# A change to a kernel

A Trainium2 kernel in raw Bass. Each change is traced through the code before it is run; then its result is given, and at the end why.

## The inputs

From the reference program:

~~~python
D_MODEL = 1024
BATCH = 1
SEQ = 256
DEPTH = 2
N_A_LAYERS = DEPTH // 2
N_B_LAYERS = DEPTH - N_A_LAYERS
PLE_DIM = 256
DN_ALPHA = (2.0 * DEPTH) ** 0.25
DN_BETA = (8.0 * DEPTH) ** -0.25
NORM_EPS = 1e-5
ML_HEADS = 8
ML_QK_DIM = D_MODEL // (2 * ML_HEADS)
ML_V_DIM = D_MODEL // ML_HEADS
ML_CHUNK = 64
ML_Q_END = ML_HEADS * ML_QK_DIM
ML_K_END = 2 * ML_HEADS * ML_QK_DIM
ML_V_END = ML_K_END + ML_HEADS * ML_V_DIM
ML_I_END = ML_V_END + ML_HEADS
ML_F_END = ML_I_END + ML_HEADS
ML_IN_COLS = ML_F_END + D_MODEL
MLA_HEADS = 8
MLA_NOPE_DIM = 128
MLA_ROPE_DIM = 64
MLA_V_DIM = 128
MLA_KV_RANK = 256
MLA_Q_RANK = 384
ROPE_THETA = 10000.0
ATTN_BLOCK = 128
PEER_HEADS = 8
PEER_N_KEYS = 128
PEER_N_EXPERTS = PEER_N_KEYS * PEER_N_KEYS
PEER_KEY_DIM = 256
PEER_HALF = PEER_KEY_DIM // 2
PEER_TOPK = 16
PEER_BLOCK = 128
DEPTH_2 = 1
RET_HEADS = 4
RET_QK_DIM = 128
RET_V_DIM = 256
RET_CHUNK = 128
RET_QK_W = RET_HEADS * RET_QK_DIM
RET_V_W = RET_HEADS * RET_V_DIM
def setup_inputs(seed=0):
    out = dict(first_inputs(seed))
    for name, value in second_inputs(seed + 1).items():
        if name != "x":
            out[name + "_2"] = value
    return out
def setup_inputs(seed=0):
    import zlib
    import numpy as np
    out = dict(_drawn_inputs(seed))
    spreads = {}
    factors = {'kv_norm_g': 4.924, 'b_q_norm_g': 6.532, 'na_rel_bias_2': 8.0, 'ffn2_post_norm_2': 3.654}
    for name, (base, spread) in spreads.items():
        noise = np.random.default_rng([zlib.crc32(name.encode()), seed]).standard_normal(out[name].shape)
        drawn = base * np.exp(spread * noise) if base else spread * noise
        out[name] = __import__('jax').numpy.asarray(drawn.astype(out[name].dtype))
    for name, factor in factors.items():
        out[name] = (out[name] * factor).astype(out[name].dtype)
    return out
~~~

## The kernel

This version passes the check below. Parts that the changes do not touch are left out, as marked.

~~~python
from contextlib import ExitStack
import numpy as np
import concourse.bass as bass
from concourse import mybir
P = 128
D = 1024
T = 256
TB = T // P
KC = D // P
RING = 4
BODY = 8
F32 = mybir.dt.float32
# ... lines 13 to 21 left out
DN_ALPHA = (2.0 * LAYERS) ** 0.25
# ... lines 23 to 32 left out
GATE_ROWS = [slice(0, H8), slice(32, 32 + H8)]
GATE_WIDTH = 32 + H8
KV_RANK, ROPE, Q_RANK = 256, 64, 384
LATENTS = KV_RANK + ROPE + Q_RANK
MLA_SCALE = (128 + 64) ** -0.5
TOPK = 16
# ... lines 39 to 47 stand in the diff
NA_SCALE = 64 ** -0.5
FF_TILES = 2816 // P
PEER_TILES = [("wq", 16), ("keys", 2), ("u", EXPERT_TILES), ("ple_proj", 2), ("v", EXPERT_TILES), ("ple_gate", 8)]
# ... lines 51 to 68 left out
    out, at = {}, 0
# ... lines 70 to 85 left out
        out += [((name, "out", h - 1), 1)] if h else []
        out += [((name, "probs", h), 1)]
    return out + [((name, "out", H8 - 1), 1)]
# ... lines 89 to 102 stand in the diff
    [("gates", 1), ("a_qk", 8), ("gate_cols", 1)]
    + attention_order("ml", ["decay", "scores"], ["out"])
    + turn("ml_out") + turn("ln0_0") + peer_slots(0) + turn("ln0_1") + turn("x1")
# ... lines 106 to 113 left out
SPLIT_STAGES = {"a_qk", "a_v", "a_og", "a_out", "b_out", "wq0", "u0", "v0", "ple_gate0", "kv_q_down", "wq1", "u1", "v1", "ple_gate1", "ffn1_in", "ffn1_out",
# ... lines 115 to 117 left out
TILE_NAMES = [name for name, n in STREAM for _ in range(n)]
TURNED_STAGES = ("a_out", "wq0", "ple_gate0", "kv_q_down", "wq1", "ple_gate1", "ffn1_in", "rqk", "ret_out", "mix_out",
                 "ffn2_in")
# ... lines 121 to 127 stand in the diff
        for j in range(n if name in SPLIT_STAGES else 0):
            k = int(low_on_pool(name, j))
            done[k] += 1
# ... lines 131 to 133 left out
SLOT = starts(SLOT_ORDER)
SECOND = starts([(name, n - (FIRST_GROUP if name in ("u0", "u1") else 0)) for name, n in STREAM
                 if name in ("wq0", "u0", "wq1", "u1", "ffn1_in", "nqk", "ffn2_in")])
# ... lines 137 to 140 left out
def program(nc, a, out):
    with ExitStack() as ctx:
        def sbuf(name, shape, dt=F32):
            return ctx.enter_context(nc.sbuf_tensor(name, shape, dt))
        def sem(name):
            return ctx.enter_context(nc.semaphore(name))
# ... lines 147 to 149 left out
        big = sbuf("big", [P, EXPERT_TILES * T])
        X = sbuf("X", [P, TB, D])
# ... lines 152 to 155 left out
        SC = sbuf("SC", [P, 4096])
        tops = sbuf("tops", [P, 1024])
        ident = sbuf("ident", [P, P])
        iota = sbuf("iota", [P, P])
# ... lines 160 to 166 left out
        def shaped(v, *shape):
            if len(shape) == 1:
                return v
            names = "abcd"[:len(shape)]
            return v.rearrange(f"p ({' '.join(names)}) -> p {' '.join(names)}",
                               **{k: s for k, s in zip(names, shape)})
        def buf(at, *shape):
            return shaped(big[:, at:at + int(np.prod(shape))], *shape)
        BK = 2048
        acc = ps[:, 0:4, :]
        def acc_rows(tb):
            return ps[:, 2 * tb:2 * tb + 2, :].rearrange("p a b -> p (a b)")
# ... lines 179 to 193 stand in the diff
        latent_diag = shaped(tops[:, 0:512], TB, 2, P)
        TV = shaped(tops[:, 0:512], TB, 2 * H8, TOPK)
        TI = shaped(tops[:, 512:1024].bitcast(U32), TB, 2 * H8, TOPK)
        TIf = shaped(ps[:, 1, :], TB, 2 * H8, TOPK)
        firsts = shaped(ps[:, 2, :], TB, 2 * H8, TOPK)
        FI = shaped(SC[:, 2048:2304].bitcast(U32), TB, H8, TOPK)
        halves = [SC[:, 2304 + k * T:2304 + (k + 1) * T].bitcast(U32) for k in range(2)]
        HL = shaped(ps[:, 0, :], 2, TB, H8, TOPK)
        FV = shaped(SC[:, 3328:3584], TB, H8, TOPK)
        route_index = [shaped(tops[:, k * T:(k + 1) * T], TB, H8, TOPK) for k in range(2)]
# ... lines 204 to 219 left out
        staged = sem("staged")
        x_hi_ready = sem("x_hi_ready")
        xt_split = sem("xt_split")
# ... lines 223 to 229 stand in the diff
        slot_moved = [sem(f"slot_moved{i}") for i in range(4)]
        acc_full = sem("acc_full")
        acc_moved = sem("acc_moved")
# ... lines 233 to 242 left out
        rows_in = sem("rows_in")
# ... lines 244 to 266 left out
        probs_ready = sem("probs_ready")
        logits_ready = sem("logits_ready")
        routes_ready = sem("routes_ready")
# ... lines 270 to 278 stand in the diff
        inner_step = sem("inner_step")
        decay_wanted = sem("decay_wanted")
        stored = sem("stored")
        def tile_here(pe, i, turns=0):
# ... lines 283 to 289 left out
        def part_free(eng, i, turns=0):
# ... lines 291 to 295 left out
        def used(name):
            return slice(0, LATENTS if name == "kv_q_down" else D)
        def take_high(act, name, j, turns=0):
# ... lines 299 to 302 left out
        def low_here(eng, n, turns=0):
            on, count = LOW[n]
            eng.wait_ge(tiles_low[on], turns * BODY + count)
        def take_low(eng, name, j, turns=0):
# ... lines 307 to 309 left out
            eng.tensor_tensor(part(w_lo, i)[:, at], tile(i)[:, at], part(w_hi, i)[:, at], ALU.subtract
                              ).then_inc(tiles_low[LOW[n][0]], 1)
        def slot_free(pe, s, turns=0):
            if s >= 4:
                pe.wait_ge(slot_moved[s % 4], turns + s // 4)
        def slot_here(eng, s, turns=0):
            eng.wait_ge(slot_full[s % 4], turns + s // 4 + 1)
        def moved(eng, s, n=1):
            for k in range(max(s, s + n - 4), s + n):
                eng.wait_ge(slot_moved[k % 4], k // 4 + 1)
        def full(ins, s):
            return ins.then_inc(slot_full[s % 4], 1)
        def free(ins, s):
            return ins.then_inc(slot_moved[s % 4], 1)
# ... lines 324 to 330 left out
        def head_rows(h):
            return slice(64 * (h % 2), 64 * (h % 2) + 64)
        class Steps:
            def __init__(self, eng, s):
                self.eng, self.sem, self.n = eng, s, 0
            def __call__(self, ins):
                ins.then_inc(self.sem, 1)
                self.n += 1
            def wait(self):
                self.eng.wait_ge(self.sem, self.n)
# ... lines 341 to 414 left out
        CONSTS = [(ident[:], "ident"), (iota[:], "iota"), (ml_sel[0:H8], "ml_sel"), (ml_mask, "ml_mask"),
# ... lines 416 to 419 left out
        def _(sp):
# ... lines 421 to 429 left out
            def stream(name, w):
                n, j = w.shape[0], 0
                if n >= 3 * BODY:
                    for j in range(BODY):
                        load(name, w, j)
                    looped = LOOPED_U if name in ("u0", "u1") else n - n % BODY
                    with sp.Fori(1, looped // BODY, 1) as turns:
# ... lines 437 to 446 left out
            for tb in range(TB):
                for f in range(2):
                    at = slice(512 * f, 512 * f + 512)
# ... lines 450 to 453 left out
        def _(pool):
# ... lines 455 to 459 left out
            def load_rows(k, wait=None):
                if k:
                    pool.wait_ge(rows_used, k)
                if wait:
                    pool.wait_ge(*wait)
# ... lines 465 to 471 stand in the diff
                for j in range(BODY):
                    take_low(pool, name, j)
                with pool.Fori(1, LOOPED_U // BODY, 1) as turns:
                    for j in range(BODY):
                        take_low(pool, name, j, turns)
# ... lines 477 to 494 stand in the diff
                for f in range(2):
                    at = slice(512 * f, 512 * f + 512)
# ... lines 497 to 499 left out
            def sum_first(name, total, addend):
                n = SUM_TURNS.index(name)
                pool.wait_ge(products_here, 3 * n + 1)
                for f in range(2):
                    at = slice(512 * f, 512 * f + 512)
# ... lines 505 to 508 left out
            for layer in range(LAYERS):
# ... lines 510 to 512 left out
                load_rows(2 * layer + 1, (tiles_gated, tiles_with_gates(layer, EXPERT_TILES - 1)))
# ... lines 514 to 525 left out
            for dst, name in ((ret_cos, "ret_cos"), (ret_sin, "ret_sin"), (na_colmask, "na_colmask"),
                              (ret_logit, "ret_logit"), (ret_up, "ret_up"), (ret_down, "ret_down")):
                src = a[name] if name != "ret_logit" else a[name].to_broadcast([P, 2 * RET_H])
# ... lines 529 to 538 left out
        def _(pe):
# ... lines 540 to 564 left out
            def first_tall(name, s, turn):
# ... lines 566 to 575 left out
                for k in range(KC):
                    if k % 2 == 0:
                        moved(pe, SLOT[f"turn_{turn}"] + k // 2)
# ... lines 579 to 637 left out
            def split_to_acc(name, width=D, per_tile=1, turn=None):
                for k in range(0, KC, per_tile):
                    if turn and k % 2 == 0:
                        moved(pe, SLOT[f"turn_{turn}"] + k // 2)
# ... lines 642 to 660 left out
            def turn_normed(name):
                n, first = LN_TURNS.index(name), SLOT[f"turn_{name}"]
                pe.wait_ge(rows_in, 16 * sum(ROW_SETS[:n + 1]))
                for q in range(4):
                    slot_free(pe, first + q)
                    for c in range(2):
                        nc.tensor.matmul(bank(first + q)[:, c * T:(c + 1) * T].rearrange("p (a b) -> p a b", a=TB),
                                         rows[:, 1, (2 * q + c) * P:(2 * q + c + 1) * P],
                                         ident[:, None, :].to_broadcast([P, TB, P]), start=(c == 0), stop=False)
# ... lines 670 to 722 left out
            def tokens(src):
# ... lines 724 to 727 left out
            s = SLOT["gates"]
# ... lines 729 to 761 left out
            moved(pe, SLOT["a_qk"], 8)
            ml_first(0)
            for h in range(H8):
# ... lines 765 to 767 left out
                moved(pe, SLOT[("ml", "scores", h)])
# ... lines 769 to 780 left out
            def peer(layer):
# ... lines 782 to 785 left out
                for half in range(2):
                    moved(pe, SLOT[f"wq{layer}"], 8 * half + 8)
# ... lines 788 to 797 left out
                                if tb == 0 and g == 0 and j == 0:
                                    begins_tile(mm)
                            full(mm, s)
# ... lines 801 to 807 stand in the diff
                for k, src in enumerate((route_index[0], FV, route_index[1])):
                    for tb in range(TB):
                        at = T * (k // 2) + tb * P
                        mm = nc.tensor.transpose(routes[:, k % 2, at:at + P], src[:, tb].rearrange("p h k -> p (h k)"),
                                                 ident[:])
                mm.then_inc(routes_here, 1)
# ... lines 814 to 829 stand in the diff
                for n in range(4):
                    s = SLOT[f"ple_proj{layer}"] + n
                    slot_free(pe, s)
                    tb, at = n // 2, 512 * (n % 2)
                    for c in range(2):
                        mm = nc.tensor.matmul(bank(s), pT[:, c, tb * P:(tb + 1) * P],
# ... lines 836 to 840 left out
                def down(j, turns=0):
                    pe.wait_ge(staged, turns * BODY + (EXPERT_TILES * layer + j + 1))
                    split_wide(f"v{layer}", j, (x_hi, x_lo), j % BODY, j == 0, j == EXPERT_TILES - 1, turns)
                for j in range(BODY):
                    down(j)
                with pe.Fori(1, EXPERT_TILES // BODY - 1, 1) as turns:
                    for j in range(BODY, 2 * BODY):
                        down(j, turns - 1)
                for j in range(EXPERT_TILES - BODY, EXPERT_TILES):
# ... lines 850 to 886 left out
            to_acc("uq_rope", lambda k, tb: latT[:, 2 + k, tb * P:(tb + 1) * P], 3, width=512,
                   here=lambda k: moved(pe, SLOT["latents"] + 1 + k // 2))
            moved(pe, SLOT["latents"])
# ... lines 890 to 919 left out
            moved(pe, SLOT["up_k"], 4)
            moved(pe, SLOT["rope"], 3)
            moved(pe, SLOT["uq_nope"])
# ... lines 923 to 925 left out
            moved(pe, SLOT["uq_nope"], 4)
            def b_out_of(h, blocks=None):
                moved(pe, SLOT[("mla", "out", h)])
                split_wide("b_out", h, (x_hi, x_lo), h, h == 0, h == H8 - 1, blocks=blocks)
            for h in range(H8):
# ... lines 931 to 941 left out
                moved(pe, s)
# ... lines 943 to 953 left out
            def ffn(n, turn):
# ... lines 955 to 958 left out
                with pe.Fori(1, 2 * FF_TILES // BODY, 1) as turns:
# ... lines 960 to 983 left out
            def na_out(h):
                moved(pe, SLOT[("na", "probs", h)])
# ... lines 986 to 991 left out
            moved(pe, SLOT["nqk"], 8)
# ... lines 993 to 1018 left out
            moved(pe, SLOT["turn_rqk"], 4)
            acc_gone(pe, "rv")
            ret_scores(0)
            for h in range(RET_H):
# ... lines 1023 to 1026 left out
                moved(pe, SLOT[("ret", "scores", h)])
# ... lines 1028 to 1035 left out
            moved(pe, SLOT[("na", "out", H8 - 1)])
# ... lines 1037 to 1046 left out
        def _(act):
            step = Steps(act, act_step)
            sqrts = [0]
            S = nc.scalar
# ... lines 1051 to 1058 left out
            def rms_root(src, at):
# ... lines 1060 to 1062 left out
                S.activation(col[:, 1, at:at + 1], col[:, 2, at:at + 1], ACT.Sqrt, scale=1.0 / D, bias=eps[:, 0:1]
                             ).then_inc(sqrt_done, 1)
            def roots_by_block(name):
                n = LN_TURNS.index(name)
                act.wait_ge(mean_ready, n + 1)
                for f in range(2):
                    at = slice(512 * f, 512 * f + 512)
                    S.activation(X[:, 0, at], X[:, 0, at], ACT.Identity, bias=col[:, 2, 0:1]).then_inc(first_centred, 1)
                    square_roots(1, f)
            def turned(name, dst, gain=None):
                for q in range(2):
# ... lines 1074 to 1077 left out
                    else:
                        for c in range(2):
                            k = 2 * q + c
                            ins = S.mul(dst[:, k, :], bank(s)[:, c * T:(c + 1) * T], cols[:, gain + k:gain + k + 1])
                            if c == 0:
                                step(ins)
                        free(ins, s)
            def turned_parts(name, gain=None):
                for q in range(4):
                    s = SLOT[f"turn_{name}"] + q
                    slot_here(act, s)
                    if gain is None:
                        ins = S.copy(x_hi[:, 2 * q:2 * q + 2, :].rearrange("p a b -> p (a b)"), bank(s))
                    else:
                        for c in range(2):
                            k = 2 * q + c
                            ins = S.mul(x_hi[:, k, :], bank(s)[:, c * T:(c + 1) * T], cols[:, gain + k:gain + k + 1])
                    ins.then_inc(x_hi_ready, 1)
# ... lines 1096 to 1136 left out
            def log_sigmoid_part(dst, src, tmp):
                step(S.activation(tmp, src, ACT.Abs))
                step.wait()
                step(S.activation(tmp, tmp, ACT.Exp, scale=-1.0))
                step.wait()
                return S.activation(dst, tmp, ACT.Ln, bias=1.0)
# ... lines 1143 to 1151 left out
            S.activation(ml_rows[0:H8, 9, :], ml_rows[0:H8, 8, :], ACT.Exp, scale=-1.0).then_inc(floor_ready, 1)
# ... lines 1153 to 1157 left out
            def ml_decay(h):
                s = SLOT[("ml", "decay", h)]
                slot_here(act, s)
                if h >= 2:
                    moved(act, SLOT[("ml", "scores", h - 2)])
                step(S.activation(ml_w[:, h % 2, 0:T], bank(s)[:, 0:T], ACT.Exp, scale=-1.0,
                                  bias=gate_cols[:, 0, h:h + 1]))
                step.wait()
                ins = S.activation(ml_w[:, h % 2, T:T + P], bank(s)[:, T:T + P], ACT.Exp, scale=-1.0,
                                   bias=gate_cols[:, 1, h:h + 1])
                free(ins, s)
# ... lines 1169 to 1185 left out
            def peer(layer):
# ... lines 1187 to 1189 left out
                for half in range(2):
                    for tb in range(TB):
                        for g in range(2):
# ... lines 1193 to 1195 left out
                            free(S.copy(SC[:, at:at + 512], bank(s)), s)
                def experts(j, turns=0):
                    s = u_slot(layer, j)
                    slot_here(act, s, turns * 2)
                    free(S.activation(expert_rows(j, turns), bank(s)[:, 0:T], ACT.Gelu), s)
                def second_of(j):
                    if j >= FIRST_GROUP + 4:
                        act.wait_ge(gelus_done, gelus_before(j - 3))
                    take_second(f"u{layer}", j - FIRST_GROUP, u_slot(layer, j))
                def gelus_before(j):
                    return (EXPERT_TILES - FIRST_GROUP) * layer + j - FIRST_GROUP
                def experts_with_gates(j):
                    done, total = gated_before(j), seconds[:, (SECOND[f"u{layer}"] + j - FIRST_GROUP) % 4]
                    moved(act, u_slot(layer, j))
                    if done < T:
                        ins = S.activation(expert_rows(j, 0)[:, done:T], total[:, done:T], ACT.Gelu)
                        if not done:
                            ins.then_inc(gelus_done, 1)
# ... lines 1214 to 1217 left out
                        S.activation(gelu_of(j)[:, 0:done], total[:, 0:done], ACT.Gelu).then_inc(gelus_done, 1)
                        act.wait_ge(gelus_done, gelus_before(j + 1))
                        act.sem_inc(gelu_ready, 1)
# ... lines 1221 to 1262 stand in the diff
                    experts_with_gates(j)
                def stage(j, turns=0):
                    act.wait_ge(tiles_begun, turns * BODY + (TILE[f"v{layer}"] + j - BODY + 2))
                    S.copy(x_hi[:, j % BODY, :], expert_rows(j, turns)).then_inc(staged_hi, 1)
                act.wait_ge(tiles_gated, tiles_with_gates(layer, EXPERT_TILES - 2))
                stage(0)
                stage(1)
                with act.Fori(0, EXPERT_TILES // BODY - 1, 1) as turns:
# ... lines 1271 to 1273 left out
                act.wait_ge(tiles_gated, tiles_with_gates(layer, EXPERT_TILES - 1))
                for j in range(EXPERT_TILES - BODY + 1, EXPERT_TILES):
                    take_high(act, f"v{layer}", j)
                    if j + 1 < EXPERT_TILES:
                        stage(j + 1)
                    n = j - (EXPERT_TILES - BODY + 2)
# ... lines 1280 to 1306 left out
            for tb in range(TB):
                act.wait_ge(latents_here, tb + 1)
                for k, (lo, hi) in enumerate(((0, KV_RANK), (KV_RANK + ROPE, LATENTS))):
                    step.wait()
                    step(S.activation(sq_junk[:, 0:hi - lo], latent[:, tb, lo:hi], ACT.Square, scale=(hi - lo) ** -0.5,
                                      accum_out=col[:, 2, 2 * tb + k:2 * tb + k + 1]))
                step.wait()
                S.activation(col[:, 1, 2 * tb:2 * tb + 2], col[:, 2, 2 * tb:2 * tb + 2], ACT.Sqrt, bias=eps[:, 1:2]
                             ).then_inc(sqrt_done, 1)
            for q, parts in ((1, ((2, GAIN_Q), (3, GAIN_Q + 1))), (2, ((4, GAIN_Q + 2),)),
# ... lines 1317 to 1319 left out
                for c, (k, gain) in enumerate(parts):
                    ins = S.mul(latT[:, k, :], bank(s)[:, c * T:(c + 1) * T], cols[:, gain:gain + 1])
                    if c + 1 < len(parts):
                        step(ins)
                free(ins, s)
            for tb in range(TB):
                acc_here(act, "uq_rope", tb)
                ins = S.copy(q_rope[:, tb].rearrange("p a h c -> p h a c"),
                             acc_rows(tb)[:, 0:512].rearrange("p (h a c) -> p h a c", h=H8, a=2))
                ins.then_inc(acc_moved, 1)
# ... lines 1330 to 1339 left out
            def exponents(name, n, h, dst, parts, scale):
                act.wait_ge(maxima_ready, n + h + 1)
                for tb, (lo, hi) in enumerate(parts):
                    src = bank(SLOT[(name, "scores", h)]) if name == "mla" else na_s[:, h % 2]
                    step(S.activation(dst[:, h % 2, lo:hi], src[:, lo:hi], ACT.Exp, scale=scale,
                                      bias=col[:, 2 + h % 2, 8 + tb:9 + tb],
# ... lines 1346 to 1367 left out
            def ffn(n):
# ... lines 1369 to 1382 left out
                with act.Fori(1, looped, 1) as turns:
# ... lines 1384 to 1475 left out
        def _(dve):
# ... lines 1477 to 1479 left out
            def tt(out, x, y, op):
                step(V.tensor_tensor(out, x, y, op))
# ... lines 1482 to 1486 left out
            def wait():
                step.wait()
            def by_halves(op):
                for f in range(2):
                    for tb in range(TB):
                        op(tb, slice(512 * f, 512 * f + 512))
# ... lines 1493 to 1502 left out
            def turned(name, dst, gain=None):
                for q in range(2, 4):
# ... lines 1505 to 1508 left out
                    else:
                        for c in range(2):
                            k = 2 * q + c
                            ins = V.tensor_scalar(dst[:, k, :], bank(s)[:, c * T:(c + 1) * T],
                                                  cols[:, gain + k:gain + k + 1], None, ALU.mult)
                            if c == 0:
                                step(ins)
                        free(ins, s)
            def turned_parts(name, gain=None):
                low_parts(name, 0, 4, gain)
            def low_parts(name, first, last, gain=None):
                for q in range(first, last):
                    s = SLOT[f"turn_{name}"] + q
                    dve.wait_ge(x_hi_ready, 4 * PART_TURNS.index(name) + q + 2)
                    if gain is None:
                        c = slice(2 * q, 2 * q + 2)
                        ins = V.tensor_tensor(x_lo[:, c, :], bank(s).rearrange("p (a b) -> p a b", a=2),
                                              x_hi[:, c, :], ALU.subtract)
                    else:
                        for c in range(2):
                            k = 2 * q + c
                            ins = V.scalar_tensor_tensor(out=x_lo[:, k, :], in0=bank(s)[:, c * T:(c + 1) * T],
                                                         scalar=cols[:, gain + k:gain + k + 1], in1=x_hi[:, k, :],
                                                         op0=ALU.mult, op1=ALU.subtract)
                    free(ins, s)
# ... lines 1534 to 1549 left out
            def rows_here():
                counts["rows"] += 1
                dve.wait_ge(rows_in, 16 * sum(ROW_SETS[:counts["rows"]]))
# ... lines 1553 to 1562 left out
            def layer_norm(name, turn):
                for tb, total in enumerate((X[:, 0, :], acc_rows(1))):
                    acc_here(dve, name, tb)
                    ins = V.scalar_tensor_tensor(out=total, in0=X[:, tb, :], scalar=DN_ALPHA, in1=acc_rows(tb),
                                                 op0=ALU.mult, op1=ALU.add)
                    if tb == 0:
                        ins.then_inc(acc_moved, 1)
                        acc_moved_up_to(name, 0)
                    else:
                        step(ins)
# ... lines 1573 to 1585 left out
                for f in range(2):
                    at = slice(512 * f, 512 * f + 512)
                    V.scalar_tensor_tensor(out=X[:, 1, at], in0=total[:, at], scalar=mv[:, 1, 0:1],
                                           in1=rows[:, 0, at], op0=ALU.subtract, op1=ALU.mult).then_inc(turn_ready, 1)
# ... lines 1590 to 1621 left out
            def post_norm(name, weight, halves=False):
                for tb in range(TB):
# ... lines 1624 to 1626 left out
                    for f in range(2 if halves else 1):
                        at = slice(512 * f, 512 * f + 512) if halves else slice(0, D)
# ... lines 1629 to 1638 left out
            V.tensor_tensor(x_lo[:], XT, x_hi[:], ALU.subtract).then_inc(xt_split, 1)
            lows("a_qk", 0, 2)
            s = SLOT["gates"]
# ... lines 1642 to 1654 left out
            tt(R(4), R(4), R(2), ALU.subtract)
# ... lines 1656 to 1659 left out
            tt(R(6), R(0), R(5), ALU.subtract)
# ... lines 1661 to 1664 left out
            tt(R(8), R(5), R(7), ALU.add)
# ... lines 1666 to 1675 left out
            def weighted_scores(h):
                s = SLOT[("ml", "scores", h)]
                slot_here(dve, s)
                moved(dve, SLOT[("ml", "decay", h)])
# ... lines 1680 to 1683 left out
            def head_stats(h):
                moved(dve, SLOT[("ml", "out", h)])
# ... lines 1686 to 1691 left out
                for tb in range(TB):
                    ts(ml_hn[:, tb, h * P:(h + 1) * P], ml_raw[:, tb, h, 0:P], mv[:, H8 * tb + h, 0:1], None,
                       ALU.subtract)
# ... lines 1695 to 1703 left out
            tt(c16(3), c16(2), gate_cols[:, 2:4, :], ALU.max)
# ... lines 1705 to 1707 left out
            tt(col[:, 3, :], col[:, 2, :], col[:, 2, :], ALU.mult)
            wait()
            tt(col[:, 4, :], col[:, 3, :], mv[:, :, 1], ALU.mult)
# ... lines 1711 to 1713 left out
            tt(col[:, 5, :], col[:, 1, :], col[:, 2, :], ALU.mult)
# ... lines 1715 to 1739 left out
            def routing(layer):
                for tb in range(TB):
                    top16([SC[:, tb * 2048 + j * P:tb * 2048 + (j + 1) * P] for j in range(16)],
# ... lines 1743 to 1748 left out
                c = shaped(SC[:, 0:2048], H8, TOPK, TOPK)
                for tb in range(TB):
                    tt(c, v(firsts, tb)[:, :, 0, :, None].to_broadcast([P, H8, TOPK, TOPK]),
                       v(TV, tb)[:, :, 1, None, :].to_broadcast([P, H8, TOPK, TOPK]), ALU.add)
# ... lines 1753 to 1763 left out
                tt(fv, fv, top[:, :, None].to_broadcast([P, 16, TOPK]), ALU.subtract)
# ... lines 1765 to 1768 left out
                for tb in range(TB):
                    for k in range(2):
                        lists = TIf[:, tb].rearrange("p (h c) k -> p h c k", c=2)
                        tt(c, HL[:, k, tb, :, :, None].to_broadcast([P, H8, TOPK, TOPK]),
                           iota[:, None, None, 0:TOPK].to_broadcast([P, H8, TOPK, TOPK]), ALU.is_equal)
                        wait()
                        tt(c, c, lists[:, :, k, None, :].to_broadcast([P, H8, TOPK, TOPK]), ALU.mult)
# ... lines 1776 to 1779 left out
            def gates_from_exps(layer):
# ... lines 1781 to 1786 left out
                tt(fv, fv, col[:, 3, 0:16, None].to_broadcast([P, 16, TOPK]), ALU.mult)
                wait()
                dve.sem_inc(routes_ready, 1)
            def peer(layer):
                turned_parts(f"ln{layer}_0")
                lows_and_sums(f"wq{layer}", 1, 16, peer_q, lambda tb: scaled_rows(f"ln{layer}_0", tb))
                moved(dve, SLOT[f"scores{layer}"], 8)
# ... lines 1794 to 1814 stand in the diff
                def sum_of(j):
                    add_second(f"u{layer}", j - FIRST_GROUP, u_slot(layer, j),
                               seconds[:, (SECOND[f"u{layer}"] + j - FIRST_GROUP) % 4])
                def gate_tile(j):
                    done, k = gated_before(j), tiles_with_gates(layer, j)
                    dve.wait_ge(gelu_ready, k)
# ... lines 1821 to 1835 stand in the diff
                for j in range(EXPERT_TILES - 2, EXPERT_TILES):
                    sum_of(j)
                    gate_tile(j)
                def stage(j, turns=0):
                    dve.wait_ge(staged_hi, turns * BODY + (EXPERT_TILES * layer + j + 1))
                    V.tensor_tensor(x_lo[:, j % BODY, :], expert_rows(j, turns), x_hi[:, j % BODY, :],
                                    ALU.subtract).then_inc(staged, 1)
                stage(0)
                stage(1)
                with dve.Fori(0, EXPERT_TILES // BODY - 1, 1) as turns:
# ... lines 1846 to 1848 left out
                for j in range(EXPERT_TILES - BODY + 1, EXPERT_TILES):
                    take_low(dve, f"v{layer}", j)
                    if j + 1 < EXPERT_TILES:
# ... lines 1852 to 1857 left out
                else:
                    for tb in range(TB):
                        dve.wait_ge(sigmoids_here, TB + tb + 1)
                        tt(ple_sig[:, tb, :], acc_rows(tb), ple_side[:, tb, :], ALU.mult)
# ... lines 1862 to 1867 left out
            tt(X[:, 1, :], X[:, 1, :], ple_sig[:, 1, :], ALU.add)
# ... lines 1869 to 1880 left out
            ts(turns_[:], turns_[:], ROUND, None, ALU.subtract)
# ... lines 1882 to 1896 left out
            def rotate(o1, o2, x1, x2, cos, sin, tmp, pause=lambda n: None):
                wait()
                tt(o1, x1, cos, ALU.mult)
                tt(tmp, x2, sin, ALU.mult)
                tt(o2, x1, sin, ALU.mult)
                pause(0)
                wait()
                tt(o1, o1, tmp, ALU.subtract)
                pause(1)
                wait()
                tt(tmp, x2, cos, ALU.mult)
                pause(2)
                wait()
                tt(o2, o2, tmp, ALU.add)
# ... lines 1911 to 1915 left out
            def latent_roots(tb):
                counts["sqrt"] += 1
                dve.wait_ge(sqrt_done, counts["sqrt"])
                at = slice(2 * tb, 2 * tb + 2)
# ... lines 1920 to 1937 left out
            for tb in range(TB):
                bc = lambda v: v[:, None, :].to_broadcast([P, H8, 32])
# ... lines 1940 to 1944 left out
            def maxima(h, src, parts, scale):
# ... lines 1946 to 1948 left out
                ts(col[:, 2 + h % 2, 8:10], col[:, 2 + h % 2, 10:12], -scale, None, ALU.mult)
# ... lines 1950 to 1972 left out
            for h in range(H8):
# ... lines 1974 to 1981 left out
                free(V.tensor_tensor(x_lo[:, h, :], bank(s)[:, 0:T], x_hi[:, h, :], ALU.subtract), s)
            layer_norm("b_out", "ln1_0")
            peer(1)
            def ffn(n):
                base, looped = SLOT[f"ffn{n}"], 2 * FF_TILES // BODY
                def product(j, turns=0):
                    at = slice(j, j + 1) if isinstance(turns, int) else ds(turns * 4 + j, 1)
# ... lines 1989 to 1997 left out
                    V.tensor_tensor(act_lo[:, at, :], inner, act_hi[:, at, :], ALU.subtract).then_inc(inner_step, 1)
# ... lines 1999 to 2007 left out
                with dve.Fori(1, looped, 1) as turns:
# ... lines 2009 to 2024 left out
            for tb in range(TB):
                v = na_bias[:, tb].rearrange("p h r c -> p (h r) c")
                tt(v, v, na_colmask[:, None, :].to_broadcast([P, 32, 64]), ALU.add)
                lows("rqk", 5 + 2 * tb, min(7 + 2 * tb, 8))
            wait()
            tt(ret_lg[:, 3, :], ret_lg[:, 2, :], ret_lg[:, 1, :], ALU.subtract)
            lows("rv", 0, 2)
            acc_gone(dve, "rqk")
            for tb in range(TB):
                bc = lambda v: v[:, None, :].to_broadcast([P, 2 * RET_H, 64])
# ... lines 2035 to 2057 left out
            def na_low(h):
                s = SLOT[("na", "out", h)]
                dve.wait_ge(na_out_hi, h + 1)
                free(V.tensor_tensor(na_lo[head_rows(h), h // 2, :], bank(s)[head_rows(h), 0:T],
                                     na_hi[head_rows(h), h // 2, :], ALU.subtract), s)
# ... lines 2063 to 2137 left out
def constants():
# ... lines 2139 to 2148 left out
    return {
        "ident": np.eye(P, dtype=f),
        "iota": np.tile(np.arange(P, dtype=f), (P, 1)),
# ... lines 2152 to 2160 left out
def layout(i):
    w, wmix = i["a_w_in"][0], i["w_mix_in_2"][0]
    gate_w = np.zeros((D, GATE_WIDTH), w.dtype)
    for g, at in enumerate(GATE_ROWS):
        gate_w[:, at] = w[:, 2048 + g * H8:2048 + (g + 1) * H8]
    kv_up, uq = i["kv_w_up"].reshape(KV_RANK, H8, 2 * P), i["b_w_uq"][0].reshape(Q_RANK, H8, P + ROPE)
    at = np.clip(np.arange(64)[None, :] - np.arange(64)[:, None] + 15, 0, 30)
# ... lines 2168 to 2194 left out
    for l in range(LAYERS):
# ... lines 2196 to 2199 left out
        m[f"u{l}"] = np.ascontiguousarray(
            i["peer_u"][l].reshape(EXPERT_TILES, P, KC, P).transpose(0, 3, 2, 1)).reshape(EXPERT_TILES, P, D)
        m[f"v{l}"] = i["peer_v"][l].reshape(EXPERT_TILES, P, D)
# ... lines 2203 to 2220 left out
~~~

## The check

Each version is built for the chip and then run in the instruction-level simulator with its race detector on. The run must end, and the outputs must be finite and agree with the reference within bounds. A version can fail by a data race, a semaphore race, a deadlock, NaN or inf, wrong values, a read of memory that it has not written, or a refusal by the build. The simulator fills memory that was never written with NaN and refuses most reads of bytes that still belong to an earlier tile.

## Change 1, to the kernel above

~~~diff
--- before.py
+++ after.py
@@ -39,9 +39,10 @@
 EXPERT_TILES = 128
 GROUP = 4
 GROUPS = T // GROUP
-LOOPED_U = 48
-FIRST_GROUP = 52
-EXPS_AT = 40
+PIECES = 3
+LOOPED_U = 40
+ROUTES_AT = 42
+FIRST_GROUP = 45
 RET_H = 4
 FILLERS = {"latents": 8, "ml_out": 24, "ln0_0": 8, "ln0_1": 8, "ln1_0": 8, "ln1_1": 8, "rms1": 24, "rms2": 26, "rms3": 26}
 RET_SCALE = 128 ** -0.5
@@ -89,14 +90,19 @@
 def peer_slots(layer):
     return [(f"wq{layer}", 16), (f"scores{layer}", 8), (f"u{layer}", EXPERT_TILES + GROUPS),
             (f"ple_proj{layer}", 4)]
+def after(n):
+    return FIRST_GROUP + (5 * n) // 4
+GROUP_AT = {after(n): n for n in range(GROUPS)}
+def groups_before(j):
+    return sum(after(n) < j for n in range(GROUPS))
 def u_slot(layer, j):
-    return SLOT[f"u{layer}"] + j + min(max(j - FIRST_GROUP, 0), GROUPS)
+    return SLOT[f"u{layer}"] + j + groups_before(j)
 def group_slot(layer, n):
-    return u_slot(layer, FIRST_GROUP + n) + 1
+    return u_slot(layer, after(n)) + 1
 def tiles_with_gates(layer, j):
     return (EXPERT_TILES - FIRST_GROUP - 1) * layer + j - FIRST_GROUP
 def gated_before(j):
-    return GROUP * min(max(j - FIRST_GROUP, 0), GROUPS)
+    return GROUP * groups_before(j)
 def turn(name):
     return [(f"turn_{name}", 4)]
 SLOT_ORDER = (
@@ -121,7 +127,7 @@
 def low_on_pool(name, j):
     if name in TURNED_STAGES:
         return j == 0
-    return name in ("u0", "u1") and (j < FIRST_GROUP or (j < FIRST_GROUP + GROUPS and j % 2 == 1))
+    return name in ("u0", "u1")
 def low_counts():
     out, done = [], [0, 0]
     for name, n in STREAM:
@@ -179,15 +185,16 @@
         def bank(s):
             return ps[:, 4 + s % 4, :]
         rows = SC[:, 2 * 1024:4 * 1024].rearrange("p (r n) -> p r n", r=2)
-        gated_rows = shaped(SC[:, 0:1024], 2, GROUP, P)
-        place = shaped(SC[:, 1024:2048], 2, GROUP, P)
-        distance = shaped(SC[:, 2048:3072], 2, GROUP, P)
+        gated_rows = shaped(SC[:, 0:1536].bitcast(BF16), 2, PIECES, GROUP, P)
+        one_hots = shaped(SC[:, 1536:2560].bitcast(BF16), 2, 2, GROUP, P)
+        gate_low = SC[:, 2560:2560 + T]
+        gate_rest = SC[:, 3584:3584 + T]
+        rounded = SC[:, 3840:4096].bitcast(BF16).rearrange("p (k t) -> p k t", k=2)
         gelus = shaped(SC[:, 3072:3584], 2, T)
         routes = ps[:, 0:2, :]
-        slots = SC[:, 3584:3584 + T]
         def gelu_of(j):
             return ps[:, 2 + j % 2, 0:T] if gated_before(j) < T else gelus[:, j % 2]
-        pT = shaped(SC[:, 0:512], 2, T)
+        pT = shaped(SC[:, 3584:4096], 2, T)
         expert_tokens = big[:, :].rearrange("p (e t) -> p t e", t=T)
         seconds = shaped(tops[:, 0:1024], 4, T)
         diag = shaped(tops[:, 0:T], TB, P)
@@ -223,7 +230,7 @@
         mla_out_hi = sem("mla_out_hi")
         na_out_hi = sem("na_out_hi")
         routes_here = sem("routes_here")
-        routes_turned = sem("routes_turned")
+        one_hots_ready = sem("one_hots_ready")
         tile_landed = [sem(f"tile_landed{i}") for i in range(RING)]
         tiles_begun = sem("tiles_begun")
         slot_full = [sem(f"slot_full{i}") for i in range(4)]
@@ -270,9 +277,7 @@
         softmax_wanted = sem("softmax_wanted")
         softmax_exps = sem("softmax_exps")
         gate_rows = sem("gate_rows")
-        place_rows = sem("place_rows")
-        distances = sem("distances")
-        distances_abs = sem("distances_abs")
+        gate_low_rows = sem("gate_low_rows")
         gelu_ready = sem("gelu_ready")
         gates_kept = sem("gates_kept")
         tiles_gated = sem("tiles_gated")
@@ -465,7 +470,7 @@
                 for r in range(ROW_SETS[k]):
                     pool.dma_start(rows[:, r, :], a[f"rows{k}"][r:r + 1, :].to_broadcast([P, D])).then_inc(rows_in, 16)
             def load_p(layer):
-                moved(pool, group_slot(layer, GROUPS - 1))
+                pool.wait_ge(gate_rows, 2 * (GROUPS * layer + 1))
                 pool.dma_start(pT, a[f"p{layer}"]).then_inc(p_in, 16)
             def experts(layer):
                 name = f"u{layer}"
@@ -477,18 +482,8 @@
                 for j in range(LOOPED_U, EXPERT_TILES):
                     if low_on_pool(name, j):
                         take_low(pool, name, j)
-                    if j == FIRST_GROUP + GROUPS:
+                    if j == EXPERT_TILES - 8:
                         load_p(layer)
-                    n = j - FIRST_GROUP + 2
-                    if n == 0:
-                        pool.wait_ge(routes_turned, layer + 1)
-                    if 0 <= n < GROUPS:
-                        if n >= 2:
-                            pool.wait_ge(place_rows, GROUPS * layer + n - 1)
-                        of = slots[:, GROUP * n:GROUP * n + GROUP]
-                        nc.gpsimd.tensor_tensor(distance[:, n % 2], iota[:, None, :].to_broadcast([P, GROUP, P]),
-                                                of[:, :, None].to_broadcast([P, GROUP, P]), ALU.subtract
-                                                ).then_inc(distances, 1)
             def scale_first(name):
                 n = LN_TURNS.index(name)
                 pool.wait_ge(rows_in, 16 * sum(ROW_SETS[:n + 1]))
@@ -801,7 +796,7 @@
                 with pe.Fori(0, LOOPED_U // BODY, 1) as turns:
                     for j in range(BODY):
                         split_tall(f"u{layer}", j, u_slot(layer, j), turns)
-                for j in range(LOOPED_U, LOOPED_U + 2):
+                for j in range(LOOPED_U, ROUTES_AT):
                     split_tall(f"u{layer}", j, u_slot(layer, j))
                 pe.wait_ge(routes_ready, layer + 1)
                 acc_free(pe, f"v{layer}", TB - 1)
@@ -814,16 +809,19 @@
                 def gate_group(n):
                     s = group_slot(layer, n)
                     slot_free(pe, s)
-                    pe.wait_ge(gate_rows, GROUPS * layer + n + 1)
-                    pe.wait_ge(place_rows, GROUPS * layer + n + 1)
+                    pe.wait_ge(gate_rows, 2 * (GROUPS * layer + n + 1))
+                    pe.wait_ge(one_hots_ready, GROUPS * layer + n + 1)
+                    pe.wait_ge(gate_low_rows, GROUPS * layer + n + 1)
                     for t in range(GROUP):
-                        mm = nc.tensor.matmul(bank(s)[:, t * P:(t + 1) * P], place[:, n % 2, t],
-                                              gated_rows[:, n % 2, t], start=True, stop=True)
+                        for piece in range(PIECES):
+                            mm = nc.tensor.matmul(bank(s)[:, t * P:(t + 1) * P], one_hots[:, n % 2, 1, t],
+                                                  gated_rows[:, n % 2, piece, t],
+                                                  start=(piece == 0), stop=(piece == PIECES - 1))
                     full(mm, s)
-                for j in range(LOOPED_U + 2, EXPERT_TILES):
+                for j in range(ROUTES_AT, EXPERT_TILES):
                     (split_twin if j >= FIRST_GROUP else split_tall)(f"u{layer}", j, u_slot(layer, j))
-                    if 0 <= j - FIRST_GROUP < GROUPS:
-                        gate_group(j - FIRST_GROUP)
+                    if j in GROUP_AT:
+                        gate_group(GROUP_AT[j])
                 pe.wait_ge(p_in, 16 * (layer + 1))
                 for c in range(2):
                     tile_here(pe, TILE[f"ple_proj{layer}"] + c)
@@ -1221,42 +1219,38 @@
                 def keep_gates(n):
                     s = group_slot(layer, n)
                     slot_here(act, s)
-                    tiles = slice(FIRST_GROUP + n + 1, EXPERT_TILES)
+                    tiles = slice(after(n) + 1, EXPERT_TILES)
                     S.copy(expert_tokens[:, GROUP * n:GROUP * n + GROUP, tiles].rearrange("p t e -> p e t"),
                            bank(s).rearrange("p (t e) -> p e t", t=GROUP)[:, tiles, :]).then_inc(gates_kept, 1)
-                def distances_of(n):
-                    act.wait_ge(distances, GROUPS * layer + n + 1)
-                    S.activation(distance[:, n % 2], distance[:, n % 2], ACT.Abs).then_inc(distances_abs, 1)
-                def places(n):
-                    act.wait_ge(distances_abs, GROUPS * layer + n + 1)
+                def low_rows(n):
+                    act.wait_ge(one_hots_ready, GROUPS * layer + n + 1)
                     if n >= 2:
                         slot_here(act, group_slot(layer, n - 2))
-                    S.activation(place[:, n % 2], distance[:, n % 2], ACT.Relu, scale=-1.0, bias=1.0
-                                 ).then_inc(place_rows, 1)
+                    for t in range(GROUP):
+                        at = GROUP * n + t
+                        ins = S.mul(gated_rows[:, n % 2, 2, t], one_hots[:, n % 2, 0, t], gate_low[:, at:at + 1])
+                    ins.then_inc(gate_low_rows, 1)
                 for j in range(2, BODY):
                     take_high(act, f"u{layer}", j)
                     experts(j - 2)
-                with act.Fori(1, EXPS_AT // BODY, 1) as turns:
+                with act.Fori(1, LOOPED_U // BODY, 1) as turns:
                     for j in range(BODY):
                         take_high(act, f"u{layer}", j, turns)
                         experts(j - 2, turns)
                 act.wait_ge(softmax_wanted, layer + 1)
                 S.activation(FV[:], FV[:], ACT.Exp).then_inc(softmax_exps, 1)
-                for j in range(EXPS_AT, EXPERT_TILES):
+                for j in range(LOOPED_U, EXPERT_TILES):
                     take_high(act, f"u{layer}", j)
                     if j - 2 < FIRST_GROUP:
                         experts(j - 2)
                     else:
                         second_of(j - 2)
-                    n = j - FIRST_GROUP
-                    if 0 <= n < GROUPS:
-                        places(n)
+                    if j in GROUP_AT:
+                        low_rows(GROUP_AT[j])
                     if j - 2 >= FIRST_GROUP:
                         experts_with_gates(j - 2)
-                    if 0 <= n - 2 < GROUPS:
-                        keep_gates(n - 2)
-                    if 0 <= n + 1 < GROUPS:
-                        distances_of(n + 1)
+                    if j - 2 in GROUP_AT:
+                        keep_gates(GROUP_AT[j - 2])
                 take_high(act, f"v{layer}", 0)
                 for j in range(EXPERT_TILES - 2, EXPERT_TILES):
                     second_of(j)
@@ -1794,21 +1788,34 @@
                 routing(layer)
                 gates_from_exps(layer)
                 dve.wait_ge(routes_here, layer + 1)
-                V.tensor_copy(slots, routes[:, 0, T:2 * T]).then_inc(routes_turned, 1)
+                gates = routes[:, 1, 0:T]
+                step(V.tensor_copy(rounded[:, 0], gates))
+                wait()
+                tt(gate_rest, gates, rounded[:, 0], ALU.subtract)
+                wait()
+                step(V.tensor_copy(rounded[:, 1], gate_rest))
+                wait()
+                tt(gate_low, gate_rest, rounded[:, 1], ALU.subtract)
+                step(V.tensor_copy(routes[:, 1, :], rounded.rearrange("p k t -> p (k t)")))
+                wait()
                 def rows_of(n):
                     if n >= 2:
                         slot_here(dve, group_slot(layer, n - 2))
                     tokens = slice(GROUP * n, GROUP * n + GROUP)
-                    over = lambda v: v[:, :, None].to_broadcast([P, GROUP, P])
-                    tt(gated_rows[:, n % 2], iota[:, None, :].to_broadcast([P, GROUP, P]),
-                       over(routes[:, 0, tokens]), ALU.is_equal)
-                    wait()
-                    V.tensor_tensor(gated_rows[:, n % 2], gated_rows[:, n % 2], over(routes[:, 1, tokens]), ALU.mult
-                                    ).then_inc(gate_rows, 1)
+                    chosen = routes[:, 0, :].rearrange("p (k t) -> p k t", k=2)[:, :, tokens]
+                    V.tensor_tensor(one_hots[:, n % 2], iota[:, None, None, :].to_broadcast([P, 2, GROUP, P]),
+                                    chosen[:, :, :, None].to_broadcast([P, 2, GROUP, P]), ALU.is_equal
+                                    ).then_inc(one_hots_ready, 1)
+                    dve.wait_ge(one_hots_ready, GROUPS * layer + n + 1)
+                    for piece in range(2):
+                        part_of = routes[:, 1, piece * T + tokens.start:piece * T + tokens.stop]
+                        V.tensor_tensor(gated_rows[:, n % 2, piece], one_hots[:, n % 2, 0],
+                                        part_of[:, :, None].to_broadcast([P, GROUP, P]), ALU.mult
+                                        ).then_inc(gate_rows, 1)
                 def apply_gates(n):
                     s = group_slot(layer, n)
                     dve.wait_ge(gates_kept, GROUPS * layer + n + 1)
-                    tiles = slice(0, FIRST_GROUP + n + 1)
+                    tiles = slice(0, after(n) + 1)
                     h = expert_tokens[:, GROUP * n:GROUP * n + GROUP, tiles].rearrange("p t e -> p e t")
                     free(V.tensor_tensor(h, h, bank(s).rearrange("p (t e) -> p e t", t=GROUP)[:, tiles, :], ALU.mult),
                          s)
@@ -1821,15 +1828,14 @@
                     h = expert_rows(j, 0)[:, 0:done]
                     V.tensor_tensor(h, gelu_of(j)[:, 0:done], h, ALU.mult).then_inc(tiles_gated, 1)
                 for j in range(FIRST_GROUP, EXPERT_TILES):
-                    n = j - FIRST_GROUP
-                    if n < GROUPS:
-                        rows_of(n)
-                    if n >= 2:
+                    if j in GROUP_AT:
+                        rows_of(GROUP_AT[j])
+                    if j - 2 >= FIRST_GROUP:
                         sum_of(j - 2)
                     if not low_on_pool(f"u{layer}", j):
                         take_low(dve, f"u{layer}", j)
-                    if 0 <= n - 2 < GROUPS:
-                        apply_gates(n - 2)
+                    if j - 2 in GROUP_AT:
+                        apply_gates(GROUP_AT[j - 2])
                     if gated_before(j - 2):
                         gate_tile(j - 2)
                 take_low(dve, f"v{layer}", 0)
~~~

### Trace

1. The diff in order.
- Constants: `LOOPED_U` 48→40, `FIRST_GROUP` 52→45, new `ROUTES_AT` 42 and `PIECES` 3, and `EXPS_AT` removed.
- Slots: `after` and `groups_before` alter `u_slot`, `group_slot` and `gated_before`; `GROUP_AT` is new.
- `low_on_pool`: all u lows go to Pool.
- SC views: `gated_rows` 0:1536 (bf16), `one_hots` 1536:2560 (bf16), `gate_low` 2560:2816, `gate_rest` 3584:3840, `rounded` 3840:4096, and `pT` moved from 0:512 to 3584:4096.
- Semaphores: `one_hots_ready` and `gate_low_rows` are new. `routes_turned`, `place_rows`, `distances` and `distances_abs` are removed.
- Pool: `load_p` waits on `gate_rows` and is called at tile 120. The distance work is removed.
- PE: three bf16 matmuls per token, groups at `GROUP_AT`.
- ACT: `low_rows` replaces `places` and `distances_of`.
- DVE: splitting of the gates, a write of `routes[:, 1, :]`, and new `rows_of` and loop tests.

2. Slot arithmetic. `after(n) = 45 + 5n//4` gives 45, 46, 47, 48, 50 for n=0..4, 85 for n=32, and 45+78=123 for n=63. All are distinct and below 128. `u_slot(45)` is base+45, its group takes +46, and `u_slot(46)` is base+46+1=+47. Tile 49 has four groups before it: +53. Group 3 at tile 48 holds 48+3+1=+52, so nothing is skipped. Tile 127 is at base+127+64=+191, the last of 192. `gated_before(124)` is 256=T. The numbering is dense.

3. Counts. `tiles_with_gates(0,127)` is 127-45=82, and `gate_tile` runs for j with `gated_before(j)` nonzero, 46..127, which is 82 tiles. Layer 1 adds 128-45-1=82. This agrees.

4. View sizes. `gated_rows`: 2·3·4·128=3072 bf16, or 1536 words. `one_hots`: 2·2·4·128=2048 bf16, or 1024 words. `rounded`: 256 words make 512 bf16. All fit in SC's 4096 words.

5. Do the gate parts come from written data? The transposes place `route_index[0]` at `routes[:,0,0:256]`, `FV` at `routes[:,1,0:256]` and `route_index[1]` at `routes[:,0,256:512]`. DVE waits `routes_here`, rounds, waits, subtracts, waits, and rounds again. Each `tt` has one PSUM input at most. `step(V.tensor_copy(routes[:, 1, :], ...))` follows the waited reads of `gates` and fills all 512 fp32 words, a legal 4-byte PSUM write. `chosen` indexes k=0,1 as the two route indices. The last `wait()` also covers `gate_low`.

6. Are `one_hots` and `gated_rows` reused safely? For n=0, DVE writes `one_hots[:,0]`, increments to 1, waits 1, and writes pieces 0 and 1, so `gate_rows`=2. ACT waits `one_hots_ready` ≥1, writes piece 2 for four tokens, and increments on the last. PE needs 2, 1 and 1. For n=2, DVE waits `slot_here` of group 0, whose matmuls waited for `gate_low_rows` ≥1, so ACT's read of `one_hots[:,0,0]` has ended too. For n=63 in layer 0 PE needs 128, 64 and 64. ACT's four multiplies complete in strict FIFO order by the Trainium skill's PSUM page, and its n=2 writes wait on group 0's slot. These accesses are ordered.

7. Is there a cycle around the routing? PE stops before tile 42 for `routes_ready`. ACT's loop ends having handled tiles up to 37, then waits for `softmax_wanted`, which DVE gives from scores. PE can issue tiles 40 and 41 once ACT has freed slots 36 and 37. DVE has no u lows to take, since Pool has them all. No printed wait closes a cycle. `seconds` overlays `route_index` in `tops`, but ACT first takes tile 45 from a slot filled after PE's transposes.

8. When does `load_p` write, and over what? In layer 0 it waits `gate_rows` ≥ 2. DVE's last reads of `gate_rest` and `rounded` finished at the `wait()` before `rows_of(0)`. The start of the p transfer into 3584:4096 is therefore ordered after those words' old use.

9. Who else uses 3584:4096 afterwards? `rows = SC[:, 2 * 1024:4 * 1024]` with r=2 puts `rows[:, 1, :]` at 3072:4096. The new `pT` is exactly `rows[:, 1, 512:1024]`. Pool runs `load_rows(2 * layer + 1, (tiles_gated, tiles_with_gates(layer, EXPERT_TILES - 1)))`, which for layer 0 is `load_rows(1, (tiles_gated, 82))`. It sends `a["rows1"]` rows into `rows[:, r, :]`. The `ln0_1` turn uses `rows[:, 1, ...]` in `turn_normed`, so r=1 is loaded.

10. Does some wait keep that load behind PE's reads of `pT`? PE's reads are `pT[:, c, tb * P:(tb + 1) * P]` in `ple_proj`, after `pe.wait_ge(p_in, 16)` and after tile 127. The load waits `rows_used` ≥ 1 and `tiles_gated` ≥ 82. The 82nd gating is DVE's `gate_tile(127)`, which needs u tile 127 and ACT's gelu. Neither printed chain awaits a `ple_proj` slot. The fourth `ple_proj` bank is itself freed only when tile 127's slot is moved, so its `pT` reads fall near the row load. Old `pT` at 0:512 was outside `rows`. `rows_used` could close it only if its first increment came after `ple_proj`. Its increments are left out, but set 0 belongs to the norm before the peer stage, so a count of 1 points to that earlier use.

11. Does Pool's queue order the p transfer before the row transfer? The DMA page of the Trainium skill says that DMAs through one engine or queue are not ordered in their writes, and that the completion semaphore is needed. `p_in` is awaited by PE only, and Pool does not wait for it in the printed lines. The write-after-write on the same words is open as well, and rows data could replace p before PE reads it.

12. Other places. ACT reads `gate_low[:, at:at+1]` up to at=255, inside 2560:2816. `gelus` at 3072:3584 stays clear of the new `pT`. `rows_of(63)` reads the route banks at tile 123, before DVE's staging lets the v matmuls write them. `keep_gates` for n=63 covers tiles 124..127 and `apply_gates` 0..123, a complete split.

13. Forecast. The slot arithmetic, new semaphores and bf16 reuse hold. The fault that stands is `pT` inside `rows`: the row DMA has no printed order against PE's `ple_proj` reads or against the p DMA. The race detector should report it before any value comparison. The remaining doubt is an omitted Pool wait.

Verdict before the run: it fails with a data race (chance of passing: 13 in 100).

### Result

The version failed with a data race.

~~~text
RaceCondition: Single-core race (core 0)
WRITE(SC) without proper synchronization with prior op READ(SC) which is PE instruction #4117, but this WRITE is only synchronized with PE instructions through #4114. The current op is SDMA packets on SWDGE queue 0 (qPoolDynamic) engines 0,1,2,3,4,5,6,7,8,9,10,11,12,13,14,15 (#4 on engine 0).
Prior Instruction I-6258 :  PE Matmult wait:S[slot_moved3]>=64 out=[dt.float32@ps_set+3584:[[4096, 128], [1, 512]]] in=[dt.float32@ring_set+2560:[[4096, 128], [1, 512]], dt.float32@SC_set+3584:[[4096, 128], [1, 128]]] start_tensor_calc=True stop_tensor_calc=False tile_size=(128, 128) tile_position=(0, 0) 
Current Instruction I-1787 :  PL DMACopy out=[dt.float32@SC_set+3072:[[4096, 128], [1, 1024]]] in=[dt.float32@in_rows1_set+1024:[[0, 128], [1, 1024]]] queue=qPoolDynamic mode=Copy oob_is_err=True cce_op=AluOpType.bypass single_packet=False ant_dge_precooked=False  update:S[rows_in]+=16
~~~

## Trying a fix

Step 10 found it, on step 9's overlap: the `rows1` write to `SC` 3072, 1024 words long, covers `pT`, which PE #4117 reads at 3584; the write is ordered only through #4114. `pT` must leave `rows`, and its load must follow the last group's reads.

~~~diff
--- before.py
+++ after.py
@@ -195,5 +195,5 @@
         def gelu_of(j):
             return ps[:, 2 + j % 2, 0:T] if gated_before(j) < T else gelus[:, j % 2]
-        pT = shaped(SC[:, 3584:4096], 2, T)
+        pT = shaped(SC[:, 0:512], 2, T)
         expert_tokens = big[:, :].rearrange("p (e t) -> p t e", t=T)
         seconds = shaped(tops[:, 0:1024], 4, T)
@@ -471,5 +471,5 @@
                     pool.dma_start(rows[:, r, :], a[f"rows{k}"][r:r + 1, :].to_broadcast([P, D])).then_inc(rows_in, 16)
             def load_p(layer):
-                pool.wait_ge(gate_rows, 2 * (GROUPS * layer + 1))
+                moved(pool, group_slot(layer, GROUPS - 1))
                 pool.dma_start(pT, a[f"p{layer}"]).then_inc(p_in, 16)
             def experts(layer):
@@ -483,5 +483,5 @@
                     if low_on_pool(name, j):
                         take_low(pool, name, j)
-                    if j == EXPERT_TILES - 8:
+                    if j == EXPERT_TILES - 1:
                         load_p(layer)
             def scale_first(name):
~~~

Words 0:512 lie below `rows`, so the row DMA meets neither `pT` nor its load. They belong to `gated_rows`; group 63's freed slot proves those reads ended. Group 63 follows tile 123, so a wait at tile 120 would deadlock. After tile 127's low part, Pool owes that group nothing, and its release precedes `p_in`. Left-out users of `SC` and a later fault hidden by this one remain the doubt. Chance of passing: 85 in 100.

The patched version passed the check.

The run passes, so the race is gone; the patched version was not run on a chip. The patch cures the fault by separating the addresses, but takes back the new `pT` place and the p load at tile 120, ahead of the last groups. "`pT` must leave `rows`" is too strong: a Pool wait for the four `ple_proj` slots before `load_rows` could also order the pair, if left-out lines free them in time. That the p load must follow the groups' reads comes only from the return to words 0:512, which `gated_rows` uses, last for group 62.

## Why change 1 failed

The deciding rule, from the Trainium skill's overview, is that engines order themselves only through semaphores and that unsynchronised access to the same memory is a real hazard. Before the change `pT` lay below `rows`, so the row load needed no wait for the `ple_proj` reads. A chip could therefore multiply row parameters instead of p; that is not run.

The trace in hindsight. Steps 9 and 10 decided it. Step 10 leaned on left-out `rows_used` increments and inferred that a count of 1 belongs to an earlier use; the message bears out that no wait covered the read. Step 11 named a second fault, the p DMA against the row DMA on the same words. No run shows that pair, and in the patched version it is gone, because the two transfers write different words. Steps 2 to 6, on slot numbering, counts and reuse of the bf16 views, are consistent with the pass, since the patched version leaves those lines as they were. Step 7 is incomplete: ACT takes the high parts of tiles 40 and 41 only after its `softmax_wanted` wait, so freed slots 36 and 37 alone do not let PE issue those tiles. This closes no cycle, since DVE gives `softmax_wanted` from the scores.

To carry over. When a change moves a buffer inside a shared scratch tensor, list every view over its new words, and for each later write into them, by DMA or by an engine, check that it is ordered after the earlier reads and writes of those words, not merely after the stage before them.
